# A change to a kernel

A Trainium2 kernel in Tile. Each change is traced through the code before it is run; then its result is given, and at the end why.

## The inputs

From the reference program:

~~~python
D_MODEL = 1024
BATCH = 1
SEQ = 256
DEPTH = 1
MIX_WIDTH = 256
CONV_K = 3
GMLP_GROUPS = 4
GMLP_CHUNK = 128
HEAD_DIM = 64
SB_HEADS = MIX_WIDTH // HEAD_DIM
FOX_HEADS = MIX_WIDTH // HEAD_DIM
Q_BLOCK = 128
N_BRANCH = 4
FFN_HIDDEN = -(-8 * D_MODEL // (3 * 256)) * 256
EPS = 1e-6
IN_SPLIT_SIZES = (MIX_WIDTH, MIX_WIDTH, MIX_WIDTH, 2 * MIX_WIDTH, MIX_WIDTH, MIX_WIDTH, MIX_WIDTH,
                  MIX_WIDTH, MIX_WIDTH, MIX_WIDTH, FOX_HEADS, N_BRANCH * D_MODEL)
N_IN = sum(IN_SPLIT_SIZES)
GRID_W = 64
CTX_LEN = 256
N_HEADS = 8
HEAD_DIM_2 = D_MODEL // 16
QK_W = N_HEADS * 2 * HEAD_DIM_2
V_W = N_HEADS * 2 * HEAD_DIM_2
ATTN_SCALE = HEAD_DIM_2 ** -0.5
ROT_FREQS = HEAD_DIM_2 // 4
ROPE_BASE = 10000.0
LAMBDA_STD = 0.1
F_GROUPS = 4
F_GROUP_DIM = D_MODEL // 8
F_W = F_GROUPS * F_GROUP_DIM
Q_OFF = 0
K_OFF = Q_OFF + QK_W
V_OFF = K_OFF + QK_W
F_OFF = V_OFF + V_W
GA_OFF = F_OFF + F_W
GF_OFF = GA_OFF + D_MODEL
PROJ_W = GF_OFF + D_MODEL
N_GROUPS = 4
def setup_inputs(seed=0):
    out = dict(first_inputs(seed))
    for name, value in second_inputs(seed + 1).items():
        if name != "x":
            out[name + "_2"] = value
    return out
def setup_inputs(seed=0):
    import zlib
    import numpy as np
    out = dict(_drawn_inputs(seed))
    spreads = {}
    factors = {'gmlp_ln_g': 5.027,
     'gmlp_ln_b': 8.0,
     'fox_q_norm_g': 7.164,
     'fox_k_norm_g': 6.886,
     'b_mod_2': 3.91,
     'norm1_g_2': 8.0,
     'norm2_g_2': 7.775,
     'lam_q1_2': 64.0,
     'lam_k1_2': 64.0,
     'lam_q2_2': 6.037,
     'lam_k2_2': 5.57,
     'subln_g_2': 8.0,
     'b_router_group_2': 8.0,
     'b_router_expert_2': 8.0,
     'final_g_2': 8.15}
    for name, (base, spread) in spreads.items():
        noise = np.random.default_rng([zlib.crc32(name.encode()), seed]).standard_normal(out[name].shape)
        drawn = base * np.exp(spread * noise) if base else spread * noise
        out[name] = __import__('jax').numpy.asarray(drawn.astype(out[name].dtype))
    for name, factor in factors.items():
        out[name] = (out[name] * factor).astype(out[name].dtype)
    return out
~~~

## The kernel

This version passes the check below. Parts that the changes do not touch are left out, as marked.

~~~python
import math
from contextlib import ExitStack
import numpy as np
import concourse.bass as bass
import concourse.tile as tile
from concourse import mybir
F32 = mybir.dt.float32
F32R = mybir.dt.float32r
BF = mybir.dt.bfloat16
I32 = mybir.dt.int32
AF = mybir.ActivationFunctionType
OP = mybir.AluOpType
AX = mybir.AxisListType
PSUM = bass.MemoryType.PSUM
EPS = 1e-6
D = 1024
# ... lines 17 to 23 stand in the diff
    parts = []
    parts.append(np.eye(128))
    parts.append((p[None, :] < p[:, None]).astype(np.float64))
    parts.append((p[:, None] <= p[None, :]).astype(np.float64))
    fm = float(np.finfo(np.float32).max)
    parts.append(np.where(p[None, :] <= p[:, None], fm, -fm))
    parts.append(np.broadcast_to(np.arange(CAP)[None, :], (128, CAP)))
    parts.append((p[:, None] < p[None, :]).astype(np.float64))
    ad = 2 * np.pi * ((p[:, None] * p[None, :]) % 128) / 128
    parts.append(np.concatenate([np.cos(ad), np.sin(ad)], 1) / math.sqrt(128))
# ... lines 34 to 42 left out
    ac = ((tok % 64).astype(f32)[:, None] * inv[None, :]).astype(np.float64)
    cos = np.concatenate([np.cos(ar), np.cos(ar), np.cos(ac), np.cos(ac)], 1)
    sin = np.concatenate([-np.sin(ar), np.sin(ar), -np.sin(ac), np.sin(ac)], 1)
    rp = np.stack([cos, sin], 1).reshape(2, 128, 128).transpose(1, 0, 2).reshape(128, 256)
    parts.append(rp)
    offs = np.cumsum([0] + [a.shape[1] for a in parts])
    return np.ascontiguousarray(np.concatenate(parts, 1).astype(np.float32)), [int(o) for o in offs]
CONST, COFF = host_consts()
def bc_rows(ap, n):
    return bass.AP(tensor=ap.tensor, offset=ap.offset, ap=[[0, 128], [1, n]])
def body(tc, ins, consts, out, dbg=None, cap=CAP):
    nc = tc.nc
    ctx = ExitStack()
    E = ctx.enter_context
    g = {k: v for k, v in ins.items()}
# ... lines 58 to 64 stand in the diff
        return ap.bitcast(F32)
    def A4():
        return pa.tile([128, 512], F32, name="acc")
    def X4(parts=128):
        return px.tile([128, 512], F32, name="aux")
    def show(name, t):
        if name in dbg:
            nc.sync.dma_start(dbg[name], t)
    mm = nc.tensor.matmul
    def ka(x, k):
        return x[k // 4][:, k % 4] if isinstance(x, list) else x[:, k]
    def ta(x, t):
        return x[t] if isinstance(x, list) else x[:, t]
    def act(o, i, f=AF.Copy, **k):
        nc.scalar.activation(o, i, f, **k)
    tt = nc.vector.tensor_tensor
    ts = nc.vector.tensor_scalar
    stt = nc.vector.scalar_tensor_tensor
    def split(src, hi, lo, scale=None):
        if scale is None:
            act(hi, src)
            tt(lo, src, f32(hi), op=OP.subtract)
        else:
# ... lines 88 to 124 stand in the diff
    nc.gpsimd.memset(mhalf, -0.5)
    ones = cst.tile([128, 128], F32, name="ones")
    nc.gpsimd.memset(ones, 1.0)
    def rsqrt(dst, src):
# ... lines 129 to 149 stand in the diff
            p = X4()
            for t in range(2):
                nc.tensor.transpose(p[:, t * 128:t * 128 + 128], xn[t][:, kt * 128:kt * 128 + 128], ident)
            if B is None:
                split(p[:, :256], ka(hi, kt), ka(lo, kt), scale=A(kt))
            else:
                y = T("yT", [128, 256], bufs=2)
                ts(y, p[:, :256], A(kt), B(kt), op0=OP.mult, op1=OP.add)
                split(y, ka(hi, kt), ka(lo, kt))
        own.close()
    more = []
    turn = [0]
    prio = [0]
    class W:
        def __init__(self, rv, width, pool_lo=()):
            a = rv.shape[1]
            self.sa = max(1, 1024 // width)
            self.h, self.l = [], []
            for i, a0 in enumerate(range(0, a, self.sa)):
                n = min(self.sa, a - a0)
                h = hl.tile([128, 1024], F32R, name="wh")
                l = hl.tile([128, 1024], F32R, name="wl")
                h = h[:, :n * width].rearrange("p (a n) -> p a n", a=n)
                l = l[:, :n * width].rearrange("p (a n) -> p a n", a=n)
                act(h, rv[:, a0:a0 + n])
                (nc.gpsimd if i in pool_lo else nc.vector).tensor_tensor(l, rv[:, a0:a0 + n], f32(h), op=OP.subtract)
                self.h.append(h)
                self.l.append(l)
        def __call__(self, k, cs=slice(None)):
            i, r = divmod(k, self.sa)
            return self.h[i][:, r, cs], self.l[i][:, r, cs]
# ... lines 181 to 190 stand in the diff
            if not split_:
                return rv
            return W(rv, width, pool_lo)
    def mm3(ps, L, R, start, stop):
        (lh, ll), (rh, rl) = L, R
        mm(ps, lh, rh, start=start, stop=False, skip_group_check=True)
        mm(ps, lh, rl, start=False, stop=False, skip_group_check=True)
        mm(ps, ll, rh, start=False, stop=stop, skip_group_check=True)
    def kview(ap):
        return ap.rearrange("(k p) n -> p k n", p=128)
    def tok_proj(X, view, specs, width, nk=8, ptile=A4):
        xh, xl = X
        ps = [ptile() for _ in range(2)]
        kt = 0
        per = 2048 // width if width in (256, 512, 1024) else 4
# ... lines 206 to 216 stand in the diff
        xh, xl = X
        ps = [ptile() for _ in range(2)]
        for kt in range(0, nk, 4):
            w_ = wload([(view[:, kt:kt + 4, c0:c0 + 512], 0)], 512)
            for k in range(4):
                for j in range(4):
                    js = slice(j * 128, j * 128 + 128)
                    mm3(ps[j // 2][:, (j % 2) * 256:(j % 2) * 256 + 256], w_(k, js),
                        (ka(xh, kt + k), ka(xl, kt + k)), kt + k == 0 and j % 2 == 0, kt + k == nk - 1)
        return ps
    wm = g["w_mod_2"][0].rearrange("(p k) n -> p k n", k=8)
    csil = cst.tile([128, 2, 8], F32, name="csil")
    ctmp = cst.tile([128, 2, 8], F32, name="ctmp")
    nc.scalar.dma_start(csil[:, 0], g["c_2"][0].rearrange("(p k) -> p k", k=8))
    nc.scalar.dma_start(csil[:, 1], g["c_ctx_2"].rearrange("(p k) -> p k", k=8))
    act(ctmp, csil, AF.Tanh, scale=0.5)
    stt(csil, ctmp, 1.0, csil, op0=OP.add, op1=OP.mult)
    ts(csil, csil, 0.5, None, op0=OP.mult)
    G12 = []
    mods = {}
# ... lines 237 to 243 stand in the diff
        for v in range(2 if ch < 4 else 1):
            if ch < 4:
                ac = T("ac", [128, 512])
            else:
                if ch % 2 == 0:
                    acp[0] = T("ac", [128, 2, 512])
# ... lines 250 to 287 stand in the diff
        nc.scalar.dma_start(lnb[:, 0], bc_rows(g["gmlp_ln_g"], 256))
        nc.scalar.dma_start(lnb[:, 1], bc_rows(g["gmlp_ln_b"], 256))
        qkg = T("qkg", [128, 2, 64])
        nc.scalar.dma_start(qkg[:, 0], bc_rows(g["fox_q_norm_g"], 64))
        nc.scalar.dma_start(qkg[:, 1], bc_rows(g["fox_k_norm_g"], 64))
        ts(qkg[:, 0], qkg[:, 0], 0.125, None, op0=OP.mult)
        bfb = T("bfb", [128, 4])
        nc.scalar.dma_start(bfb, bc_rows(g["fox_forget_b"], 4))
# ... lines 296 to 301 left out
        yT = [(T(f"yh{i}", [128, 2, S], F32R), T(f"yl{i}", [128, 2, S], F32R)) for i in range(4)]
        wcT = T("wcT", [128, 4, 128])
        p = X4()
        for i in range(4):
            nc.tensor.transpose(p[:, i * 128:i * 128 + 128], wsp[:, i], ident)
        tt(wcT, p.rearrange("p (g t) -> p g t", g=4), caus[:, None, :].to_broadcast([128, 4, 128]), op=OP.mult)
        ps = feat_proj(X, wv, 1280)
        sqT = T("sqT", [128, 2, S])
# ... lines 310 to 312 left out
        ps = tok_proj(X, wv, [(1792, 512, 0)], 512)
# ... lines 314 to 369 left out
        ps = tok_proj(X, wv, [(2304, 512, 0)], 512)
# ... lines 371 to 374 left out
        ps = tok_proj(X, wv, [(1024, 256, 0), (2816, 4, 256)], 260)
# ... lines 376 to 390 left out
        act(nab, nab, AF.Ln, bias=1.0)
        lf = T("lf", [128, 2, 4])
        stt(lf, fx, 0.0, nab, op0=OP.min, op1=OP.subtract)
# ... lines 394 to 424 left out
        def fox(h):
# ... lines 426 to 439 left out
            act(w[:, 0:128], w[:, 0:128], AF.Exp, bias=m[:, 2:3], accum_out=m[:, 4:5])
            act(w[:, 128:384], w[:, 128:384], AF.Exp, bias=m[:, 3:4], accum_out=m[:, 5:6])
            r = T("fr", [128, 2], bufs=2)
            nc.vector.reciprocal(r, m[:, 4:6])
            ts(w[:, 0:128], w[:, 0:128], r[:, 0:1], None, op0=OP.mult)
            ts(w[:, 128:384], w[:, 128:384], r[:, 1:2], None, op0=OP.mult)
            pvT(w, "f", h)
        for j in range(2):
            fox(2 * j)
            fox(2 * j + 1)
            pv("f", j, fvv, yT[3])
        gelu2(vv, vv, [128, 2, 256])
        ts(vv, vv, 0.5, None, op0=OP.mult)
# ... lines 453 to 456 left out
            nc.vector.bn_aggr(mv[:, t], st[:, t, 0:nc.vector.BN_STATS_DIM])
        ts(mv[:, :, 1], mv[:, :, 1], EPS, None, op0=OP.add)
        rv_ = T("rv_", [128, 2])
        rsqrt(rv_, mv[:, :, 1])
        for t in range(2):
# ... lines 462 to 467 stand in the diff
        act(cb, ps[0].rearrange("p (j t) -> p j t", j=2))
        act(cc, ps[1].rearrange("p (j t) -> p j t", j=2))
        ps = feat_proj(X, wv, 512)
        xc = T("xc", [128, 2, S + 2])
        nc.gpsimd.memset(xc[:, :, 0:2], 0.0)
        tt(xc[:, :, 2:S + 2], cc, ps[0].rearrange("p (j t) -> p j t", j=2), op=OP.mult)
        u2 = T("u2", [128, 2, S])
        gelu2(ps[1].rearrange("p (j t) -> p j t", j=2), u2, [128, 2, 256])
        for j in range(2):
            o = cc[:, j]
            ts(o, xc[:, j, 0:S], col("w_conv", 0 + j), None, op0=OP.mult)
            stt(o, xc[:, j, 1:S + 1], col("w_conv", 2 + j), o, op0=OP.mult, op1=OP.add)
            stt(o, xc[:, j, 2:S + 2], col("w_conv", 4 + j), o, op0=OP.mult, op1=OP.add)
        tt(cc, cc, cb, op=OP.mult)
        split(cc, yT[0][0], yT[0][1])
        for t in range(2):
            p = X4()
            for j in range(2):
                o = j * 256
                mm(p[:, o:o + 256], vv[:, t, j * 128:j * 128 + 128], wcT[:, 2 * j:2 * j + 2].rearrange("p g t -> p (g t)"), start=j == 0, stop=False, skip_group_check=True)
                mm(p[:, o:o + 256], ones[0:1, :], bsr[:, o:o + 256], start=False, stop=True, skip_group_check=True)
# ... lines 489 to 506 left out
        def branch(n, gts, first):
            wb = g["w_branch"][0, n].rearrange("(k p) m -> p k m", p=128)
            w_ = wload([(wb, 0)], 1024)
            for q in range(4):
                p = A4()
                for e in range(2):
                    m = 2 * q + e
                    for k in range(2):
                        mm3(p[:, e * 256:e * 256 + 256], w_(k, slice(m * 128, m * 128 + 128)),
                            (yT[n][0][:, k], yT[n][1][:, k]), e == 0 and k == 0, k == 1)
                pv_ = p.rearrange("p (e t) -> p e t", e=2)
                gs = gts[q // 2][:, q % 2 * 2:q % 2 * 2 + 2]
                ms_ = mg[:, 2 * q:2 * q + 2]
                if first:
                    stt(ms_, gs, 1.0, pv_, op0=OP.add, op1=OP.mult)
                else:
                    stt(gs, gs, 1.0, pv_, op0=OP.add, op1=OP.mult)
                    tt(ms_, ms_, gs, op=OP.add)
        order = (2, 3, 0, 1)
        gts = out_gates(order[0])
        for i, n in enumerate(order):
# ... lines 528 to 535 stand in the diff
        wo = kview(g["w_out"][0])
        for c in range(2):
            ps = tok_proj((mgh, mgl), wo, [(c * 512, 512, 0)], 512)
# ... lines 539 to 558 stand in the diff
            n = int(np.prod(shape[1:])) * 4
# ... lines 560 to 575 stand in the diff
            kc.append(T("kc", [128, 4, S]))
            for i in range(2):
                act(kc[c][:, 2 * i:2 * i + 2], ps[i].rearrange("p (j t) -> p j t", j=2))
        def ctx_values(c):
            ps = tok_proj((ch_, cl_), w2v, [(2048 + c * 512, 512, 0)], 512)
            vcx.append(T("vc", [128, 2, 512]))
            for t in range(2):
                act(vcx[c][:, t], ps[t])
        norm_T(xt, "f", lambda k: col("norm_ffn_g", k), None, xh, xl, T)
        fi = kview(g["w_ffn_in"][0])
        fo = kview(g["w_ffn_out"][0])
        FH = 2816
        acc = [A4() for _ in range(4)]
        def ffn_in(c):
            gp, up = X4(), X4()
            for kt in range(0, 8, 4):
                w_ = wload([(fi[:, kt:kt + 4, c * 256:c * 256 + 256], 0),
                                (fi[:, kt:kt + 4, FH + c * 256:FH + c * 256 + 256], 256)], 512)
                for k in range(4):
                    for j in range(4):
                        js = slice(j * 128, j * 128 + 128)
                        mm3((gp, up)[j // 2][:, (j % 2) * 256:(j % 2) * 256 + 256], w_(k, js),
                            (ka(xh, kt + k), ka(xl, kt + k)), kt + k == 0 and j % 2 == 0, kt + k == 7)
            th = T("th", [128, 512])
# ... lines 600 to 605 left out
        def ffn_out(c, H):
            hh, hlo = H
            w_ = wload([(fo[:, 2 * c:2 * c + 2, :], 0)], 1024)
            for k in range(2):
                for t in range(2):
                    ks = slice(k * 256 + t * 128, k * 256 + t * 128 + 128)
                    for n in range(2):
                        ns = slice(n * 512, n * 512 + 512)
                        mm3(acc[2 * t + n], (hh[:, ks], hlo[:, ks]), w_(k, ns),
                            c == 0 and k == 0, c == 10 and k == 1)
        H = ffn_in(0)
        for c in range(11):
# ... lines 618 to 620 left out
            if c < 8:
                mod_acc(4 + c, T)
        for t in range(2):
            for n in range(2):
                tt(xt[:, t, n * 512:n * 512 + 512], xt[:, t, n * 512:n * 512 + 512], acc[2 * t + n], op=OP.add)
        show("h2", xt)
        for c in range(2):
# ... lines 628 to 634 stand in the diff
            return ckb[:, COFF[i] - COFF[C_DD]:COFF[i + 1] - COFF[C_DD]]
        lv = T("lv", [128, 4, 64])
        for i, nm in enumerate(("lam_q1_2", "lam_k1_2", "lam_q2_2", "lam_k2_2")):
            nc.scalar.dma_start(lv[:, i], bc_rows(g[nm], 64))
        ls = T("ls", [128, 3])
        lsc = T("lsc", [128, 64])
        for i in range(2):
            stt(lsc, lv[:, 2 * i], 1.0, lv[:, 2 * i + 1], op0=OP.mult, op1=OP.mult, accum_out=ls[:, i:i + 1])
        act(ls[:, 0:2], ls[:, 0:2], AF.Exp)
        lam0 = 0.8 - 0.6 * math.exp(-0.3 * 0)
        ts(ls[:, 2:3], ls[:, 0:1], lam0, None, op0=OP.add)
        nlam = T("nlam", [128, 1])
        tt(nlam, ls[:, 1:2], ls[:, 2:3], op=OP.subtract)
        norm_T(xt, "1", lambda k: c1(A1, k), lambda k: modc[:, k:k + 1], xh, xl, T)
        rope = cb_(C_ROPE).rearrange("p (t c d) -> p t c d", t=2, c=2)
        def rope_T(ps, name):
            dst = T(name, [128, 4, S])
            for t in range(2):
# ... lines 653 to 655 left out
                tt(xr.rearrange("p (h d) -> p h d", d=64), pv4, rope[:, t, 0][:, None, :].to_broadcast([128, 8, 64]), op=OP.mult)
# ... lines 657 to 670 left out
        def attend(h, qT, kT, vl):
            j = h % 4
            aT = T("aT", [128, 4, S])
            for t in range(2):
                e_ = []
                st_ = T("sst", [128, 8], bufs=2)
# ... lines 677 to 701 left out
            for t in range(2):
                pv_ = p[:, t * 128:t * 128 + 128]
# ... lines 704 to 717 left out
        ps = feat_proj(X, w2v, 3072)
# ... lines 719 to 766 left out
        yh = [T("yh", [128, 4, S], F32R) for _ in range(2)]
        yl = [T("yl", [128, 4, S], F32R) for _ in range(2)]
        for c in range(2):
            ps = feat_proj(X, wa, c * 512)
            for i in range(2):
                s2 = slice(2 * i, 2 * i + 2)
                g1_, g2_ = ga[c][:, s2], gf[c][:, s2]
                stt(g1_, g1_, 1.0, ps[i].rearrange("p (j t) -> p j t", j=2), op0=OP.add, op1=OP.mult)
                tt(g1_, g1_, g2_, op=OP.add)
                split(g1_, yh[c][:, s2], yl[c][:, s2], scale=0.5)
        wo2 = kview(g["w_out_2"][0])
        for c in range(2):
            ps = tok_proj((yh, yl), wo2, [(c * 512, 512, 0)], 512)
            for t in range(2):
                cs = slice(c * 512, c * 512 + 512)
                m_ = T("mo", [128, 512])
                tt(m_, ps[t], G1[:, cs], op=OP.mult)
                tt(xt[:, t, cs], xt[:, t, cs], m_, op=OP.add)
    show("x1", xt)
    NE, EH = 16, 512
    with tc.tile_pool(name="moe", bufs=1, reuse_waits="tile") as mo:
        def T(name, shape, dt=F32, bufs=1, tag=""):
# ... lines 789 to 822 stand in the diff
        def first_max(l, n, nm):
            m = T(nm + "m", [128, 2])
            nc.vector.reduce_max(m, l, axis=AX.X)
            c = T(nm + "c", [128, 2, n])
            ib = iota[:, None, 0:n].to_broadcast([128, 2, n])
            tt(c, l, m[:, :, None].to_broadcast([128, 2, n]), op=OP.is_equal)
            ts(c, c, -99.0, 99.0, op0=OP.mult, op1=OP.add)
            tt(c, c, ib, op=OP.add)
            ix = T(nm + "i", [128, 2])
            nc.vector.tensor_reduce(ix, c, axis=AX.X, op=OP.min)
            tt(c, ib, ix[:, :, None].to_broadcast([128, 2, n]), op=OP.is_equal)
            return m, c
        mg_, G = first_max(lg, 4, "rg")
        eg = T("eg", [128, 2, 4])
        tt(eg, lg, mg_[:, :, None].to_broadcast([128, 2, 4]), op=OP.subtract)
# ... lines 838 to 841 left out
        Gb = G[:, :, :, None].to_broadcast([128, 2, 4, 4])
        pen = T("pen", [128, 2, 4])
        ts(pen, G, 1e30, -1e30, op0=OP.mult, op1=OP.add)
# ... lines 845 to 859 left out
        tt(sel, O1, O2, op=OP.add)
# ... lines 861 to 863 left out
        tt(gate, gate, O2, op=OP.add)
# ... lines 865 to 875 left out
        nc.vector.tensor_copy(trib, cc_(C_TRIS))
        oneb = T("oneb", [128, 128], BF)
        nc.gpsimd.memset(oneb, 1.0)
        p = X4()
        mm(p[:, 0:16], trib, selb[:, 0], start=True, stop=True, skip_group_check=True)
        mm(p[:, 16:32], oneb, selb[:, 0], start=False, stop=False, skip_group_check=True)
        mm(p[:, 16:32], trib, selb[:, 1], start=False, stop=True, skip_group_check=True)
        mm(p[:, 32:48], oneb, selb[:, 0], start=False, stop=False, skip_group_check=True)
        mm(p[:, 32:48], oneb, selb[:, 1], start=False, stop=True, skip_group_check=True)
        rk = cst.tile([128, 2, 16], F32, name="rk")
        stt(rk, p[:, 0:32].rearrange("p (t e) -> p t e", t=2), 1.0, sel, op0=OP.add, op1=OP.mult)
        ts(rk, rk, -1.0, None, op0=OP.add)
        cnt = T("cnt", [128, 1])
        nc.vector.reduce_max(cnt, p[:, 32:48], axis=AX.X)
        cnti = cst.tile([128, 1], I32, name="cnti")
        nc.vector.tensor_copy(cnti, cnt)
        identb = T("identb", [128, 128], BF)
        nc.vector.tensor_copy(identb, ident)
        if cap < CAP:
# ... lines 895 to 900 stand in the diff
            sl = T("sl", [128, 2, 4, CAP], F32R, bufs=2)
            for t in range(2):
# ... lines 903 to 920 stand in the diff
                for f in range(2):
                    for t in range(2):
                        o = f * 256 + t * 128
                        nc.tensor.transpose(p[:, o:o + 128], slb[:, t, e + f].rearrange("p a s -> p (a s)"), identb)
                act(st_[:, e:e + 2], p.rearrange("p (f t) -> p f t", f=2))
            p = X4()
            for e in range(4):
                for t in range(2):
# ... lines 929 to 953 stand in the diff
            return th
        def down(e, th, Q):
            w2 = kview(g["w_exp_down_2"][0, e])
# ... lines 957 to 974 stand in the diff
                split(Y[n], yh_, yl_, scale=Q[2][:, e % 4:e % 4 + 1])
                for t in range(2):
                    L = Q[1][:, e % 4, t * 128:t * 128 + 128]
# ... lines 978 to 987 stand in the diff
        for t in range(2):
            for n in range(2):
                cs = slice(n * 512, n * 512 + 512)
                m_ = T("mo2", [128, 512], bufs=2, tag="yeh")
                tt(m_, acc[2 * t + n], G2[:, cs], op=OP.mult)
                tt(xt[:, t, cs], xt[:, t, cs], m_, op=OP.add)
    cv = nc.values_load(cnti[0:1, 0:1], min_val=0, max_val=256)
    with tc.If(cv > cap):
        with tc.tile_pool(name="ovf", bufs=1) as op_:
            go = op_.tile([128, 2, 16], F32, name="go")
            ts(go, rk, float(cap), None, op0=OP.is_ge)
            tt(go, go, gate, op=OP.mult)
            xf = op_.tile([128, 2, D], F32, name="xf")
            yT_ = op_.tile([128, 8, S], F32, name="yTo")
            for t in range(2):
                tt(xf[:, t], f32(xnh[:, t]), f32(xnl[:, t]), op=OP.add)
            for kt in range(8):
# ... lines 1005 to 1011 stand in the diff
                w2 = kview(g["w_exp_down_2"][0, e])
                GU = []
                for w in (w1, w3):
                    ps = [A4(), A4()]
                    for kt in range(0, 8, 4):
                        wt = wload([(w[:, kt:kt + 4], 0)], 512, split_=False)
                        for k in range(4):
                            for j in range(4):
                                mm(ps[j // 2][:, (j % 2) * 256:(j % 2) * 256 + 256], wt[:, k, j * 128:j * 128 + 128], yT_[:, kt + k],
                                   start=kt + k == 0 and j % 2 == 0, stop=kt + k == 7, skip_group_check=True)
                    GU.append(ps)
                hd_ = op_.tile([128, 4, S], F32, name="hdo")
                for i in range(2):
                    hv = hd_[:, 2 * i:2 * i + 2].rearrange("p a t -> p (a t)")
                    act(hv, GU[0][i], AF.Tanh, scale=0.5)
                    stt(hv, hv, 1.0, GU[0][i], op0=OP.add, op1=OP.mult)
                    stt(hv, hv, 0.5, GU[1][i], op0=OP.mult, op1=OP.mult)
                Y = [X4() for _ in range(4)]
                for kt in range(0, 4, 2):
                    wt = wload([(w2[:, kt:kt + 2], 0)], 1024, split_=False)
# ... lines 1032 to 1046 left out
    rs = rms_rstd(xt, "o", oo)
# ... lines 1048 to 1073 left out
~~~

## The check

Each version is built for the chip and then run in the instruction-level simulator with its race detector on. The run must end, and the outputs must be finite and agree with the reference within bounds. A version can fail by a data race, a semaphore race, a deadlock, NaN or inf, wrong values, a read of memory that it has not written, or a refusal by the build. The simulator fills memory that was never written with NaN and refuses most reads of bytes that still belong to an earlier tile. Tile gives a tile its slot at its first write; tiles of one tag take their slots in the order in which the code first writes them, while other ready work may be reordered; a deadlock over slots is found when the kernel is built.

## Change 1, to the kernel above

~~~diff
--- before.py
+++ after.py
@@ -17,7 +17,6 @@
 S = 256
 CAP = 64
 PRIO = 1200
-POOL_LO = {(0, 4): (1,), (2, 0): (1,)}
 C_IDENT, C_STRICT, C_CAUS, C_MIN, C_IOTA, C_TRIS, C_DD, C_CN, C_SN, C_ROPE = range(10)
 def host_consts():
     p = np.arange(128)
@@ -58,7 +57,7 @@
     dbg = dbg or {}
     cst = E(tc.tile_pool(name="cst", bufs=1))
     raw = E(tc.tile_pool(name="raw", bufs=4))
-    hl = E(tc.tile_pool(name="hl", bufs=6))
+    hl = E(tc.tile_pool(name="hl", bufs=4))
     pa = E(tc.tile_pool(name="pa", bufs=4, space=PSUM))
     px = E(tc.tile_pool(name="px", bufs=4, space=PSUM))
     def f32(ap):
@@ -88,37 +87,39 @@
             act(hi, src, scale=scale)
             stt(lo, src, scale, f32(hi), op0=OP.mult, op1=OP.subtract)
     xt = cst.tile([128, 2, D], F32, name="xt")
-    for t in range(2):
-        nc.sync.dma_start(xt[:, t], g["x"][0, t * 128:t * 128 + 128])
     ck = cst.tile([128, COFF[C_DD]], F32, name="ck")
-    nc.scalar.dma_start(ck, consts[:, :COFF[C_DD]])
+    with tc.high_priority(offset=4 * PRIO):
+        for t in range(2):
+            nc.sync.dma_start(xt[:, t], g["x"][0, t * 128:t * 128 + 128])
+        nc.sync.dma_start(ck, consts[:, :COFF[C_DD]])
     def cc_(i):
         return ck[:, COFF[i]:COFF[i + 1]]
-    ident = cc_(C_IDENT)
-    strict = cc_(C_STRICT)
-    caus = cc_(C_CAUS)
-    minm = cc_(C_MIN)
-    rows = cst.tile([48, 128], F32, name="rows")
-    rows2 = cst.tile([48, 128], F32, name="rows2")
-    rlist = [("norm_mix_g", 8), ("norm_ffn_g", 8), ("norm1_g_2", 8), ("norm2_g_2", 8), ("w_conv", 6), ("subln_g_2", 1)]
-    roff, r0 = {}, 0
-    for nm, n in rlist:
-        ap = g[nm][0]
-        src = ap.rearrange("k (j c) -> (k j) c", c=128) if nm == "w_conv" else ap.rearrange("(j c) -> j c", c=128)
-        nc.scalar.dma_start(rows[r0:r0 + n], src)
-        roff[nm] = r0
-        r0 += n
-    nc.scalar.dma_start(rows2, g["b_mod_2"][0].rearrange("(j c) -> j c", c=128))
-    NR = r0
-    cols = cst.tile([128, NR], F32, name="cols")
-    pt = X4()
-    nc.tensor.transpose(pt[:, :NR], rows[:NR, :], ident[:NR, :NR])
-    nc.vector.tensor_copy(cols, pt[:, :NR])
-    modc = cst.tile([128, 64], F32, name="modc")
-    pt = X4()
-    nc.tensor.transpose(pt[:, :48], rows2, ident[:48, :48])
-    nc.vector.tensor_copy(modc[:, 0:48], pt[:, :48])
-    nc.vector.tensor_copy(modc[:, 48:64], pt[:, :16])
+    with tc.high_priority(offset=4 * PRIO):
+        ident = cc_(C_IDENT)
+        strict = cc_(C_STRICT)
+        caus = cc_(C_CAUS)
+        minm = cc_(C_MIN)
+        rows = cst.tile([48, 128], F32, name="rows")
+        rows2 = cst.tile([48, 128], F32, name="rows2")
+        rlist = [("norm_mix_g", 8), ("norm_ffn_g", 8), ("norm1_g_2", 8), ("norm2_g_2", 8), ("w_conv", 6), ("subln_g_2", 1)]
+        roff, r0 = {}, 0
+        for nm, n in rlist:
+            ap = g[nm][0]
+            src = ap.rearrange("k (j c) -> (k j) c", c=128) if nm == "w_conv" else ap.rearrange("(j c) -> j c", c=128)
+            nc.sync.dma_start(rows[r0:r0 + n], src)
+            roff[nm] = r0
+            r0 += n
+        nc.scalar.dma_start(rows2, g["b_mod_2"][0].rearrange("(j c) -> j c", c=128))
+        NR = r0
+        cols = cst.tile([128, NR], F32, name="cols")
+        pt = X4()
+        nc.tensor.transpose(pt[:, :NR], rows[:NR, :], ident[:NR, :NR])
+        nc.vector.tensor_copy(cols, pt[:, :NR])
+        modc = cst.tile([128, 64], F32, name="modc")
+        pt = X4()
+        nc.tensor.transpose(pt[:, :48], rows2, ident[:48, :48])
+        nc.vector.tensor_copy(modc[:, 0:48], pt[:, :48])
+        nc.vector.tensor_copy(modc[:, 48:64], pt[:, :16])
     def col(nm, j):
         return cols[:, roff[nm] + j:roff[nm] + j + 1]
     mhalf = cst.tile([128, 32], F32, name="mhalf")
@@ -129,21 +130,25 @@
         nc.gpsimd.tensor_tensor(dst, src, mhalf[:, :src.free_size()].rearrange("p (a b) -> p a b", b=src.shape[-1]) if len(src.shape) == 3 else mhalf[:, :src.shape[-1]], op=OP.pow)
     def rms_rstd(src, nm, junk):
         ss = cst.tile([128, 2], F32, name="ss" + nm)
-        for t in range(2):
-            act(ta(junk, t), ta(src, t), AF.Square, accum_out=ss[:, t:t + 1])
+        act(ta(junk, 0), ta(src, 0), AF.Square, accum_out=ss[:, 0:1])
+        stt(ta(junk, 1), ta(src, 1), 1.0, ta(src, 1), op0=OP.mult, op1=OP.mult, accum_out=ss[:, 1:2])
         ms = cst.tile([128, 2], F32, name="ms" + nm)
         ts(ms, ss, 1.0 / D, EPS, op0=OP.mult, op1=OP.add)
         rs = cst.tile([128, 2], F32, name="rs" + nm)
         rsqrt(rs, ms)
         return rs
-    def norm_T(src, nm, A, B, hi, lo, T=None):
+    def norm_T(src, nm, A, B, hi, lo, T=None, inplace=False):
         own = ExitStack()
         if T is None:
             pool = own.enter_context(tc.tile_pool(name="nrm", bufs=1, reuse_waits="tile"))
             def T(name, shape, dt=F32, bufs=2):
                 return pool.tile(shape, dt, name=name, bufs=bufs)
-        xn = [T("xn", [128, D]) for _ in range(2)]
-        rs = rms_rstd(src, nm, xn)
+        if inplace:
+            xn = src
+            rs = rms_rstd(src, nm, [T("mw", [128, D]) for _ in range(2)])
+        else:
+            xn = [T("xn", [128, D]) for _ in range(2)]
+            rs = rms_rstd(src, nm, xn)
         for t in range(2):
             ts(xn[t], ta(src, t), rs[:, t:t + 1], None, op0=OP.mult)
         for kt in range(8):
@@ -181,10 +186,10 @@
     def wload(parts, width, split_=True, pool_lo=()):
         a = parts[0][0].shape[1]
         with tc.high_priority(offset=prio[0]):
-            pools = [raw] * 4 + more
+            pools = [lambda: raw.tile([128, 2048], F32, name="raw")] * 4 + more
             pool = pools[turn[0] % len(pools)]
             turn[0] += 1
-            r = pool.tile([128, 2048], F32, name="raw")
+            r = pool()
             rv = r[:, :a * width].rearrange("p (a n) -> p a n", a=a)
             for ap, c0 in parts:
                 nc.sync.dma_start(rv[:, :, c0:c0 + ap.shape[2]], ap)
@@ -206,11 +211,13 @@
         while kt < nk:
             n = min(per, nk - kt)
             w_ = wload([(view[:, kt:kt + n, c0:c0 + w], o) for c0, w, o in specs], width)
-            for k in range(n):
-                for t in range(2):
-                    s = slice(t * 128, t * 128 + 128)
-                    mm3(ps[t][:, :width], (ka(xh, kt + k)[:, s], ka(xl, kt + k)[:, s]), w_(k),
-                        kt + k == 0, kt + k == nk - 1)
+            ks = [(k, t) for k in range(n) for t in range(2)]
+            if kt + n == nk:
+                ks.sort(key=lambda x: x[1])
+            for k, t in ks:
+                s = slice(t * 128, t * 128 + 128)
+                mm3(ps[t][:, :width], (ka(xh, kt + k)[:, s], ka(xl, kt + k)[:, s]), w_(k),
+                    kt + k == 0, kt + k == nk - 1)
             kt += n
         return ps
     def feat_proj(X, view, c0, nk=8, ptile=A4):
@@ -237,7 +244,7 @@
     acp = [None]
     def mod_acc(ch, T):
         rr = []
-        n = 1 if ch < 4 else 2
+        n = 2
         for kt in range(0, 8, n):
             rr.append(T("mw", [128, n, 512]))
             nc.sync.dma_start(rr[-1], wm[:, kt:kt + n, ch * 512:ch * 512 + 512])
@@ -250,38 +257,51 @@
                 ac = acp[0][:, ch % 2]
             for k in range(8):
                 if k == 0:
-                    ts(ac, rr[0][:, 0], csil[:, v, 0:1], None, op0=OP.mult)
+                    act(ac, rr[0][:, 0], scale=csil[:, v, 0:1])
                 else:
-                    stt(ac, rr[k // n][:, k % n], csil[:, v, k:k + 1], ac, op0=OP.mult, op1=OP.add)
+                    nc.gpsimd.scalar_tensor_tensor(ac, rr[k // n][:, k % n], csil[:, v, k:k + 1], ac, op0=OP.mult, op1=OP.add)
             mods[ch, v] = ac
     def mod_fin(ch, T):
         for v in range(2 if ch < 4 else 1):
             ac = mods.pop((ch, v))
-            p = X4()
-            if ch in (4, 5, 10, 11):
-                G = G12[ch // 8][:, (ch % 2) * 512:(ch % 2) * 512 + 512]
+            if ch >= 4:
+                G = G12[ch // 2 - 2][:, (ch % 2) * 512:(ch % 2) * 512 + 512]
                 nc.scalar.dma_start(G, bc_rows(g["b_mod_2"][0, ch * 512:ch * 512 + 512], 512))
+                p = X4()
                 mm(p, ones, ac, start=True, stop=True)
                 tt(G, G, p, op=OP.add)
-            else:
+            if ch < 4 or 6 <= ch < 10:
+                p = X4()
                 for j in range(4):
                     nc.tensor.transpose(p[:, j * 128:j * 128 + 128], ac[:, j * 128:j * 128 + 128], ident)
                 o = v * 48 + ch * 4
                 md = T("md", [128, 4], bufs=2)
                 nc.vector.tensor_reduce(md, p.rearrange("p (j k) -> p j k", j=4), axis=AX.X, op=OP.add)
                 tt(modc[:, o:o + 4], modc[:, o:o + 4], md, op=OP.add)
+    def acol(nm, o, dst):
+        stt(dst, modc[:, o:o + 8], 1.0, cols[:, roff[nm]:roff[nm] + 8], op0=OP.add, op1=OP.mult)
+    A1 = cst.tile([128, 8], F32, name="A1")
+    AC = cst.tile([128, 8], F32, name="AC")
+    A2c = cst.tile([128, 8], F32, name="A2c")
+    def c1(t, j):
+        return t[:, j:j + 1]
     xh = cst.tile([128, 8, S], F32R, name="xh")
     xl = cst.tile([128, 8, S], F32R, name="xl")
     X = (xh, xl)
-    norm_T(xt, "m", lambda k: col("norm_mix_g", k), None, xh, xl)
+    with tc.high_priority(offset=3 * PRIO):
+        norm_T(xt, "m", lambda k: col("norm_mix_g", k), None, xh, xl)
     prio[0] = PRIO
     wv = kview(g["w_in"][0])
+    w2v = kview(g["w_in_2"][0])
+    cx_ = E(tc.tile_pool(name="cx", bufs=1))
+    ch_ = cx_.tile([128, 8, S], F32R, name="ch")
+    cl_ = cx_.tile([128, 8, S], F32R, name="cl")
     with tc.tile_pool(name="mix", bufs=1, reuse_waits="tile") as mx:
         def T(name, shape, dt=F32, bufs=1):
             n = int(np.prod(shape[1:])) * 4
             if 1536 < n <= 2080 and name != "ac":
                 return mx.tile(shape, dt, name=name, tag="m2", bufs=15)
-            if name == "ac":
+            if name in ("ac", "mw", "ct"):
                 return mx.tile(shape, dt, name=name, bufs=2)
             return mx.tile(shape, dt, name=name, bufs=bufs)
         lnb = T("lnb", [128, 2, 256])
@@ -462,6 +482,9 @@
             ts(vv[:, t], vv[:, t], mv[:, t, 0:1], rv_[:, t:t + 1], op0=OP.subtract, op1=OP.mult)
             tt(vv[:, t], vv[:, t], lnb[:, 0], op=OP.mult)
             tt(vv[:, t], vv[:, t], lnb[:, 1], op=OP.add)
+        for i in range(4):
+            mod_acc(i, T)
+            mod_fin(i, T)
         ps = feat_proj(X, wv, 0)
         cb = T("cb", [128, 2, S])
         cc = T("cc", [128, 2, S])
@@ -528,8 +551,12 @@
             gts2 = out_gates(order[i + 1]) if i < 3 else None
             branch(n, gts, i == 0)
             gts = gts2
-            mod_acc(i, T)
-            mod_fin(i, T)
+        acol("norm1_g_2", 8, A1)
+        acol("norm1_g_2", 56, AC)
+        ct = [T("ct", [128, D]) for _ in range(2)]
+        for t in range(2):
+            nc.scalar.dma_start(ct[t], g["ctx_2"][0, t * 128:t * 128 + 128])
+        norm_T(ct, "c", lambda k: c1(AC, k), lambda k: modc[:, 48 + k:49 + k], ch_, cl_, T, inplace=True)
         mgh, mgl = xh, xl
         for q in range(4):
             split(mg[:, 2 * q:2 * q + 2], mgh[:, 2 * q:2 * q + 2], mgl[:, 2 * q:2 * q + 2], scale=0.5)
@@ -539,20 +566,11 @@
             for t in range(2):
                 tt(xt[:, t, c * 512:c * 512 + 512], xt[:, t, c * 512:c * 512 + 512], ps[t], op=OP.add)
     show("h1", xt)
-    def acol(nm, o, dst):
-        stt(dst, modc[:, o:o + 8], 1.0, cols[:, roff[nm]:roff[nm] + 8], op0=OP.add, op1=OP.mult)
-    A1 = cst.tile([128, 8], F32, name="A1")
-    AC = cst.tile([128, 8], F32, name="AC")
-    A2 = cst.tile([128, 8], F32, name="A2")
-    acol("norm1_g_2", 8, A1)
-    acol("norm1_g_2", 56, AC)
-    def c1(t, j):
-        return t[:, j:j + 1]
     post = E(tc.tile_pool(name="post", bufs=1, reuse_waits="tile"))
-    G1 = post.tile([128, D], F32, name="G1")
-    G2 = post.tile([128, D], F32, name="G2")
-    G12 += [G1, G2]
-    w2v = kview(g["w_in_2"][0])
+    G1, G2 = [post.tile([128, D], F32, name=n) for n in ("G1", "G2")]
+    BA = post.tile([128, 2, D], F32, name="BA")
+    B2, A2 = BA[:, 0], BA[:, 1]
+    G12 += [G1, B2, A2, G2]
     hd2 = tc.tile_pool(name="att", bufs=1, reuse_waits="tile")
     with hd2 as at:
         def T(name, shape, dt=F32, bufs=1):
@@ -560,16 +578,10 @@
             if n > 4096:
                 return at.tile(shape, dt, name=name, tag="t8", bufs=1)
             if n > 2048:
-                return at.tile(shape, dt, name=name, tag="t4", bufs=16)
+                return at.tile(shape, dt, name=name, tag="t4", bufs=14)
             if n > 1024:
                 return at.tile(shape, dt, name=name, tag="t2", bufs=7)
             return at.tile(shape, dt, name=name, bufs=bufs)
-        ch_ = [T("ch_", [128, 4, S], F32R) for _ in range(2)]
-        cl_ = [T("cl_", [128, 4, S], F32R) for _ in range(2)]
-        ct = [T("ct", [128, D]) for _ in range(2)]
-        for t in range(2):
-            nc.scalar.dma_start(ct[t], g["ctx_2"][0, t * 128:t * 128 + 128])
-        norm_T(ct, "c", lambda k: c1(AC, k), lambda k: modc[:, 48 + k:49 + k], ch_, cl_, T)
         kc, vcx = [], []
         for c in range(2):
             ps = feat_proj((ch_, cl_), w2v, 1024 + c * 512)
@@ -628,7 +640,11 @@
             ctx_values(c)
         for c in range(4, 12):
             mod_fin(c, T)
-        acol("norm2_g_2", 32, A2)
+        more += [lambda n=n: cx_.tile([128, 2048], F32R, name=n).bitcast(F32) for n in ("ch", "cl")]
+        acol("norm2_g_2", 32, A2c)
+        g2b = T("g2b", [128, D])
+        nc.scalar.dma_start(g2b, bc_rows(g["norm2_g_2"], D))
+        stt(A2, A2, 1.0, g2b, op0=OP.add, op1=OP.mult)
         ckb = at.tile([128, COFF[-1] - COFF[C_DD]], F32, name="ckb", bufs=1)
         nc.scalar.dma_start(ckb, consts[:, COFF[C_DD]:])
         def cb_(i):
@@ -789,34 +805,38 @@
             return mo.tile(shape, dt, name=name, bufs=bufs, tag=tag)
         xnh = xh.rearrange("p (t k) s -> p t (k s)", t=2)
         xnl = xl.rearrange("p (t k) s -> p t (k s)", t=2)
-        xn = [T("xn", [128, D], bufs=2) for _ in range(2)]
-        rs = rms_rstd(xt, "2", xn)
-        for t in range(2):
-            ts(xn[t], xt[:, t], rs[:, t:t + 1], None, op0=OP.mult)
-            split(xn[t], xnh[:, t], xnl[:, t])
-        def B2(k):
-            return modc[:, 24 + k:25 + k]
         wr = T("wr", [128, 8, 20])
         nc.scalar.dma_start(wr[:, :, 0:4], g["w_router_group_2"][0].rearrange("(k p) n -> p k n", p=128))
         nc.scalar.dma_start(wr[:, :, 4:20], g["w_router_expert_2"][0].rearrange("(k p) n -> p k n", p=128))
         brow = T("brow", [128, 20])
         nc.scalar.dma_start(brow[:, 0:4], bc_rows(g["b_router_group_2"], 4))
         nc.scalar.dma_start(brow[:, 4:20], bc_rows(g["b_router_expert_2"], 16))
-        pl = X4()
+        urgent = tc.high_priority(offset=2 * PRIO)
+        urgent.__enter__()
+        xn = T("xn", [128, 2, D], bufs=3, tag="xg")
+        xn = [xn[:, t] for t in range(2)]
+        rs = rms_rstd(xt, "2", xn)
+        for t in range(2):
+            ts(xn[t], xt[:, t], rs[:, t:t + 1], None, op0=OP.mult)
+        pl = A4()
         for kt in range(8):
-            p = X4()
+            p = A4()
             for t in range(2):
                 nc.tensor.transpose(p[:, t * 128:t * 128 + 128], xn[t][:, kt * 128:kt * 128 + 128], ident)
-            y = T("yT", [128, 256], bufs=2)
-            ts(y, p[:, :256], c1(A2, kt), B2(kt), op0=OP.mult, op1=OP.add)
-            mm(pl[:20, :256], wr[:, kt], y, start=kt == 0, stop=kt == 7)
-        lT = T("lT", [20, S])
-        act(lT, pl[:20, :256])
-        p = X4()
-        for t in range(2):
-            nc.tensor.transpose(p[:, t * 20:t * 20 + 20], lT[:, t * 128:t * 128 + 128], ident[:20, :20])
+            y = T("yT", [128, 256], bufs=3)
+            act(y, p[:, :256], AF.Identity, scale=c1(A2c, kt), bias=modc[:, 24 + kt:25 + kt])
+            for t in range(2):
+                mm(pl[:, t * 20:t * 20 + 20], y[:, t * 128:t * 128 + 128], wr[:, kt], start=kt == 0 and t == 0, stop=kt == 7, skip_group_check=True)
+        for t in range(2):
+            y = T("ym", [128, D], bufs=2, tag="slT")
+            tt(y, xn[t], A2, op=OP.mult)
+            tt(y, y, B2, op=OP.add)
+            act(xnh[:, t], y)
+            modulated = tt(xnl[:, t], y, f32(xnh[:, t]), op=OP.subtract)
+        more.append(lambda: post.tile([128, 2048], F32, name="BA"))
+        more.append(lambda: T("rawx", [128, 2048]))
         rt = T("rt", [128, 2, 20])
-        tt(rt, p[:, :40].rearrange("p (t n) -> p t n", t=2), brow[:, None, :].to_broadcast([128, 2, 20]), op=OP.add)
+        tt(rt, pl[:, :40].rearrange("p (t n) -> p t n", t=2), brow[:, None, :].to_broadcast([128, 2, 20]), op=OP.add)
         show("rt", rt)
         lg, le = rt[:, :, 0:4], rt[:, :, 4:20]
         iota = cc_(C_IOTA)
@@ -895,6 +915,7 @@
             ov = T("ov", [128, 2, 16])
             ts(ov, rk, float(cap), 1000.0, op0=OP.is_ge, op1=OP.mult)
             tt(rk, rk, ov, op=OP.add)
+        urgent.__exit__(None, None, None)
         def gather(q):
             es = slice(4 * q, 4 * q + 4)
             slb = T("slb", [128, 2, 4, 2, CAP], BF, bufs=2)
@@ -903,18 +924,16 @@
                 for a in range(2):
                     tt(slb[:, t, :, a], iota[:, None, :].to_broadcast([128, 4, CAP]), rk[:, t, es][:, :, None].to_broadcast([128, 4, CAP]), op=OP.is_equal)
                 act(sl[:, t], slb[:, t, :, 0])
-            xg = [T("xg", [128, 8, 2, CAP], F32R, bufs=6) for _ in range(4)]
+            xg = [T("xg", [128, 8, 2, 2, CAP], F32R, bufs=3) for _ in range(2)]
             for kt in range(8):
                 p = X4()
-                n = 0
-                for part in (xnh, xnl):
+                for a, part in enumerate((xnh, xnl)):
                     for t in range(2):
-                        mm(p[:, 0:256], part[:, t, kt * 128:kt * 128 + 128], sl[:, t].rearrange("p e s -> p (e s)"), start=n == 0, stop=n == 3)
-                        n += 1
-                y = T("yT", [128, 256], bufs=2)
-                ts(y, p[:, :256], c1(A2, kt), B2(kt), op0=OP.mult, op1=OP.add)
-                for e in range(4):
-                    split(y[:, e * CAP:e * CAP + CAP], xg[e][:, kt, 0], xg[e][:, kt, 1])
+                        mm(p[:, a * 256:a * 256 + 256], part[:, t, kt * 128:kt * 128 + 128], sl[:, t].rearrange("p e s -> p (e s)"),
+                           start=a == 0 and t == 0, stop=t == 1, skip_group_check=True)
+                pv_ = p.rearrange("p (a f e s) -> p f e a s", a=2, f=2, e=2)
+                act(xg[0][:, kt], pv_[:, 0])
+                copied = nc.vector.tensor_copy(xg[1][:, kt], pv_[:, 1])
             st_ = T("slT", [128, 4, S], F32R, bufs=2)
             for e in range(0, 4, 2):
                 p = px.tile([128, 512], BF, name="aux")
@@ -929,25 +948,25 @@
                     mm(p[:, 3 * e:3 * e + 3], slb[:, t, e].rearrange("p a s -> p (a s)"), g3[:, t, 4 * q + e], start=e == 0 and t == 0, stop=t == 1, skip_group_check=True)
             gsl = T("gsl", [128, 4], bufs=2)
             nc.vector.reduce_sum(gsl, p[:, 0:12].rearrange("p (e c) -> p e c", c=3), axis=AX.X)
-            return xg, st_, gsl
-        acc = [A4() for _ in range(4)]
-        def gate_up(e, Q):
+            return xg, st_, gsl, copied
+        def gate_up(e, Q, after=None):
             GU = []
             for i, nm in enumerate(("w_exp_gate_2", "w_exp_up_2")):
                 w = kview(g[nm][0, e])
                 p = X4()
                 for kt in range(0, 8, 4):
-                    w_ = wload([(w[:, kt:kt + 4], 0)], 512, pool_lo=POOL_LO.get((i, kt), ()))
+                    with tc.issue_after(after[min(2 * i + kt // 4, 1)].ins) if after else ExitStack():
+                        w_ = wload([(w[:, kt:kt + 4], 0)], 512)
                     for k in range(4):
-                        L = Q[0][e % 4][:, kt + k].rearrange("p a s -> p (a s)")
+                        L = Q[0][e % 4 // 2][:, kt + k, e % 2].rearrange("p a s -> p (a s)")
                         wh, wl = w_(k)
                         mm(p, L, wh, start=kt + k == 0, stop=False)
                         mm(p, L, wl, start=False, stop=kt + k == 7)
-                s_ = T("gus", [64, 512], bufs=4)
+                s_ = T("gus", [128, 512], bufs=4)[0:64]
                 act(s_, p[64:128])
                 tt(s_, s_, p[0:64], op=OP.add)
                 GU.append(s_)
-            th = T("eth", [64, 512], bufs=2)
+            th = T("eth", [128, 512], bufs=2)[:64]
             act(th, GU[0], AF.Tanh, scale=0.5)
             stt(th, th, 1.0, GU[0], op0=OP.add, op1=OP.mult)
             stt(th, th, 0.5, GU[1], op0=OP.mult, op1=OP.mult)
@@ -957,18 +976,23 @@
             p = X4()
             for k in range(4):
                 nc.tensor.transpose(p[:, k * 64:k * 64 + 64], th[:, k * 128:k * 128 + 128], ident[:64, :64])
-            hT = T("hT", [128, 4, 2, CAP], F32R, bufs=2)
-            split(p[:, 0:256].rearrange("p (k s) -> p k s", k=4), hT[:, :, 0], hT[:, :, 1])
+            hT = T("hT", [128, 2, 2, CAP], F32R, bufs=2)
+            split(p[:, 0:128].rearrange("p (k s) -> p k s", k=2), hT[:, :, 0], hT[:, :, 1])
+            hN = T("hN", [128, 2, CAP], bufs=2)
+            act(hN, p[:, 128:256].rearrange("p (k s) -> p k s", k=2))
             Y = [X4(), X4()]
-            for kt in range(0, 4, 2):
-                w_ = wload([(w2[:, kt:kt + 2], 0)], 1024, pool_lo=POOL_LO.get((2, kt), ()))
-                for k in range(2):
-                    L = hT[:, kt + k].rearrange("p a s -> p (a s)")
-                    for n in range(2):
-                        ns = slice(n * 512, n * 512 + 512)
-                        wh, wl = w_(k, ns)
-                        mm(Y[n], L, wh, start=kt + k == 0, stop=False)
-                        mm(Y[n], L, wl, start=False, stop=kt + k == 3)
+            wa_ = wload([(w2[:, 0:2], 0)], 1024)
+            wb_ = wload([(w2[:, 2:4], 0)], 1024, split_=False)
+            for k in (0, 2, 3, 1):
+                for n in range(2):
+                    ns = slice(n * 512, n * 512 + 512)
+                    if k < 2:
+                        L = hT[:, k].rearrange("p a s -> p (a s)")
+                        wh, wl = wa_(k, ns)
+                        mm(Y[n], L, wh, start=k == 0, stop=False, skip_group_check=True)
+                        mm(Y[n], L, wl, start=False, stop=k == 1, skip_group_check=True)
+                    else:
+                        mm(Y[n][:64], hN[:, k - 2], wb_[:, k - 2, ns], start=False, stop=False, skip_group_check=True)
             for n in range(2):
                 yh_ = T("yeh", [128, 512], F32R, bufs=2)
                 yl_ = T("yel", [128, 512], F32R, bufs=2)
@@ -978,10 +1002,12 @@
                     mm(acc[2 * t + n], L, yh_, start=e == 0, stop=False)
                     mm(acc[2 * t + n], L, yl_, start=False, stop=e == NE - 1)
         Qs = {0: gather(0)}
-        th = gate_up(0, Qs[0])
+        th = gate_up(0, Qs[0], (modulated, Qs[0][3]))
+        acc = [A4() for _ in range(4)]
         for e in range(NE):
             if e % 4 == 2 and e + 2 < NE:
-                Qs[e // 4 + 1] = gather(e // 4 + 1)
+                with tc.issue_after(Qs[e // 4][3].ins):
+                    Qs[e // 4 + 1] = gather(e // 4 + 1)
             th2 = gate_up(e + 1, Qs[(e + 1) // 4]) if e + 1 < NE else None
             down(e, th, Qs[e // 4])
             th = th2
@@ -1005,7 +1031,7 @@
                 p = X4()
                 for t in range(2):
                     nc.tensor.transpose(p[:, t * 128:t * 128 + 128], xf[:, t, kt * 128:kt * 128 + 128], ident)
-                ts(yT_[:, kt], p[:, :256], c1(A2, kt), B2(kt), op0=OP.mult, op1=OP.add)
+                act(yT_[:, kt], p[:, :256])
             for e in range(NE):
                 w1 = kview(g["w_exp_gate_2"][0, e])
                 w3 = kview(g["w_exp_up_2"][0, e])
~~~

### Trace

1. Hunks in order.
 - `POOL_LO` is removed. `hl` goes from 6 to 4 buffers per tag (`wh`, `wl`).
 - Setup loads and the `cols`/`modc` transposes move under `high_priority`, and several DMAs move to the sync queue.
 - `rms_rstd` puts half 1 on VectorE. `norm_T` gains `inplace`.
 - `wload` calls functions instead of pools. `tok_proj` sorts its last chunk by `t`.
 - `mod_acc` loads pairs of k (`mw`, 4096 bytes) and uses ScalarE plus GpSimd. `mod_fin` fills the four entries of `G12`.
 - `ch_`/`cl_` move to pool `cx`. The context norm moves into `mix`.
 - `post` gains `BA`. Tag `t4` goes from 16 to 14.
 - `more` gains `ch` and `cl`, then `BA` and `rawx`.
 - Router logits are computed directly in `pl`. Activations are modulated before the gather.
 - `xg` becomes 2 tiles per gather with 3 slots. `issue_after` edges are added.
 - `down` runs half of k in fp32. The overflow path drops its modulation.

2. Does `hl` with 4 slots starve? A `W` of 4×512 or 2×1024 has `sa` = 2 or 1, so it makes 2 `wh` and 2 `wl`. Width 256 with 8 k has `sa` = 4, again 2. Width 260 has `sa` = 3, pieces 3 and 1. No weight needs more than 2 of 4 slots. `down` splits only `wa_`. This closes.

3. `tok_proj` sort: at nk=8, width 512, the first chunk runs k=0..3 with t alternating. The last chunk has kt=4 and order (4..7, t=0), then (4..7, t=1). Each `ps[t]` is its own bank. Start falls at kt+k=0 and stop at 7. With one chunk (width 256), each t still begins at k=0. It closes.

4. `mw` in `mix`: can two slots deadlock four tiles? DMA 0 and DMA 1 take both slots. DMA 2 needs tile 0 free, which needs k=0,1 of both v=0 and v=1. In program order v=0, k=4 comes before v=1, k=0, and k=4 needs tile 2. But v=1, k=0 writes the second `ac` slot (`name in ("ac", "mw", "ct")`, bufs=2) and depends on nothing from v=0 past its k=0, so it is ready work that can go ahead. Tile 1 frees the same way after k=2,3, then tiles 2 and 3 land. `mod_fin(i, T)` consumes both `ac` tiles before the next chunk first writes them. No cycle exists.

5. The new engine operands there: `act(ac, rr[0][:, 0], scale=csil[:, v, 0:1])` is a Copy with a [P,1] scale, as `split(Y[n], ..., scale=Q[2][...])` also uses. `nc.gpsimd.scalar_tensor_tensor` has only SBUF operands, so the no-PSUM rule holds. The Trainium skill does not list this opcode for GpSimd. From k=2 on, each Pool step reads in `ac` the partition its own core wrote.

6. `mod_fin` indices: ch 4,5 → G12[0]=G1; 6,7 → 1=B2; 8,9 → 2=A2; 10,11 → 3=G2. The column form covers 6..9, so `modc[24:32]` (shift) and `[32:40]` (scale) are filled. `A2c` then uses offset 32. `stt(A2, A2, 1.0, g2b, ...)` gives (scale+1)·g, and `g2b` is DMAed just before. The row and column forms agree.

7. The context norm in `mix`: `acol` for A1 and AC runs after all four `mod_fin`. `ct` has two slots, the junk is two `mw` tiles of 4096 bytes, and `ts(xn[t], ta(src,t), ...)` runs in place at the same index. `ka(hi, kt)` on the non-list `ch_` gives `[:, kt]`, and `feat_proj((ch_, cl_), ...)` reads the same form. `ch_` is 8·256·4 = 8192 bytes, equal to the later `[128, 2048]` tile, whose first write waits for the release of `ch_`. It closes.

8. `t4` with 14 slots: six earlier users (two `ch_`, two `cl_`, two `ct`) and the context `xn` pair are gone, while two slots were removed. During the FFN, 2 kc, 2 vc, 4 ac and 4 mw make 12, and the norm's `xn` pair reaches 14. The attention phase's total cannot be formed, since those lines are left out.

9. Router: `pl[:, t*20:t*20+20]` takes y (128×128 tokens) against `wr[:, kt]` (128×20). Start is set only at kt=0, t=0. It clears the bank's bits, so kt=0, t=1 overwrites its own columns and later ones add. This is the Trainium skill's PSUM idiom of one `first_mm` per bank with disjoint columns. Transposes use other A4 banks. `acc` is now taken after `pl` is read, so four `pa` slots suffice.

10. Gather: `p[:, 0:256]` gets hi and `[256:512]` gets lo, with start only at a=0, t=0, the same idiom. 512 = a2·f2·e2·s64, and `pv_[:, 0]` is (e,a,s), equal to `xg[0][:, kt]`. `L` picks `e % 4 // 2` and `e % 2`, then (a s)=128 columns. The one-hot selection of hi keeps the rounded value. Empty slots now give 0 rather than the shift, and no token selects them.

11. `xg` slots: xn takes one and gather 0 takes two. Gather 1 (at e=2) takes xn's slot and that of gather 0's first tile, whose last readers are gate_up(0) and gate_up(1), already traced. Gather 2 (e=6) takes gather 0's second tile (gate_up(3) came at e=2) and gather 1's first (gate_up(5) at e=4). Gather 3 repeats this. No starvation follows. The `issue_after` targets `modulated` and `Qs[0][3]` do not depend on any weight split of `gate_up`, so those edges form no cycle.

12. `down`: order k=0,2,3,1. k=0 starts all 128 rows. k=2,3 add fp32 products `hN`·`wb_` to rows 0..63, whose bits are set. k=1 closes. `hT` covers k 0,1 and `hN` covers k 2,3. Rows 64..127 keep only the lo product, which k 2,3 do not need, because fp32 carries the whole value.

13. `more` in the overflow path: `more.append(lambda: T("rawx", [128, 2048]))` draws from pool `mo`, and `with tc.If(cv > cap)` stands after that `with` has closed. With 8 entries, 96 overflow loads hit `rawx` 12 times, and no printed line trims `more`. Does its memory meet `ovf`? Tags first met before `rawx` in `mo`: xg 3·8192 = 24576, yT 3072, slT 8192, wr 640, together at least 36480 bytes. The printed `ovf` tiles are go 128, xf 8192, yTo 8192, hdo 4096, about 20608. If slots lie in tag order from the same base, they do not meet. Neither that layout nor the treatment of a closed pool is settled by the code, so this stays a risk and not a finding.

14. `BA` reuse: the readers `tt(y, xn[t], A2)` and `tt(y, y, B2)` are traced before the lambda is appended. The overflow path reads modulated `xnh + xnl` and only copies, so it needs neither. `G2` is a separate tile.

15. Weighing: every indexed change agrees and no certain fault was found. The riskiest new access is `rawx` after its pool closes, partly closed by the byte sums of step 13. Behind it come the GpSimd opcode and the reduced `t4`. The forecast is a pass, with real doubt centred on step 13.

Verdict before the run: it passes the check (chance of passing: 60 in 100).

### Result

The version was refused by the build.

~~~text
ValueError: I-872: Engine Pool is invalid for TensorScalarPtr instruction. Must be DVE. A scalar_tensor_tensor runs only on the Vector engine (DVE), and the compiler refuses the program. Use nc.vector.scalar_tensor_tensor
  line 1097, in kernel: body(tc, args, cap, out)
  line 486, in body: mod_acc(i, T)
  line 262, in mod_acc: nc.gpsimd.scalar_tensor_tensor(ac, rr[k // n][:, k % n], csil[:, v, k:k + 1], ac, op0=OP.mult, op1=OP.add)
~~~

## Trying a fix

The build refuses `nc.gpsimd.scalar_tensor_tensor` in `mod_acc`: the message calls the instruction TensorScalarPtr, names Engine Pool as invalid and requires DVE. Change 1 set this off by moving the accumulation for k=1 to 7 from `stt`, the kernel's alias of `nc.vector.scalar_tensor_tensor`, to GpSimd. The call at line 486, `mod_acc(i, T)` with i=0, reaches it first, at v=0, k=1. Step 5 of the trace checked the operands' memory but left the opcode's engine open. A repair has to put the fused multiply-add on VectorE. Splitting it into two GpSimd instructions would need a scratch tile and an intermediate result, so restoring `stt` in this one branch is smaller. The ScalarE start at k=0, the paired `mw` loads and the new position of `mod_acc` stay. No other printed GpSimd line calls this operation.

~~~diff
--- before.py
+++ after.py
@@ -260,5 +260,5 @@
                     act(ac, rr[0][:, 0], scale=csil[:, v, 0:1])
                 else:
-                    nc.gpsimd.scalar_tensor_tensor(ac, rr[k // n][:, k % n], csil[:, v, k:k + 1], ac, op0=OP.mult, op1=OP.add)
+                    stt(ac, rr[k // n][:, k % n], csil[:, v, k:k + 1], ac, op0=OP.mult, op1=OP.add)
             mods[ch, v] = ac
     def mod_fin(ch, T):
~~~

`stt` uses the engine the message demands and computes the same sum over the same eight k, with no new tile. The two `mw` slots can still turn over, because v=1, k=0 to 3 needs only the first two loads. The build stopped while tracing, so it may have hidden later faults: the space total of `mix` with `mw`, `ct` and `cx`, the 14 slots of `t4`, or `rawx` taken after `moe` closes. A pass is more likely than not. Chance of passing: 68 in 100.

The patched version was refused by the build.

~~~text
AssertionError: assertion failed: !self.released
  line 1043, in body: wt = wload([(w[:, kt:kt + 4], 0)], 512, split_=False)
  line 192, in wload: r = pool()
  line 837, in <lambda>: more.append(lambda: T("rawx", [128, 2048]))
  line 805, in T: return mo.tile(shape, dt, name=name, bufs=bufs, tag=tag)
~~~

### A second try, on top of the first

The first fault is gone: tracing now passes `mod_acc` and reaches the overflow path. Another fault, which it hid, now shows; step 13 of the trace named it as a risk. The message says that a pool was already released when `wload` called the lambda of `rawx`, which calls `mo.tile`. Change 1 appended that lambda to `more`, and the list outlives `with tc.tile_pool(name="moe", ...) as mo:`. The overflow loads stand after that block, and `pools[turn[0] % len(pools)]` still rotates over eight entries. A repair can drop this entry once the block has closed. `rawx` is the last printed append, so one `more.pop()` before `cv = nc.values_load(...)` does it, and the expert loop keeps its extra buffer. The entries `ch`, `cl` and `BA` belong to `cx` and `post`, opened through `E` and still open.

~~~diff
--- before.py
+++ after.py
@@ -1018,4 +1018,5 @@
                 tt(m_, acc[2 * t + n], G2[:, cs], op=OP.mult)
                 tt(xt[:, t, cs], xt[:, t, cs], m_, op=OP.add)
+    more.pop()
     cv = nc.values_load(cnti[0:1, 0:1], min_val=0, max_val=256)
     with tc.If(cv > cap):
~~~

After the pop, `pools` holds seven entries, all from pools still open, and `turn[0]` is taken modulo the new length, so no overflow load can reach `mo`. The risk left is a left-out line that appends to `more`, and whatever the build finds once tracing ends: space for `cx`, `mix` and `moe`, a slot deadlock over `mw` or `t4`, or an ordering cycle. Tracing got as far as the overflow loads, which favours a pass. Chance of passing: 76 in 100.

The patched version passed the check.

The run confirms that both refusals are gone and that the build finds no slot deadlock; the patched version was not run on a chip. The patch cures both faults. It gives up GpSimd's share of the accumulation and keeps the rest, `rawx` in the expert loop included. A GpSimd `tensor_tensor` add of a product formed elsewhere would keep the additions there. For `rawx`, a pool that stays open, with room for the tile, would serve too.

## Why change 1 failed

Two rules decide the case, and both come from the build's messages. `scalar_tensor_tensor` runs on VectorE alone, and the operands' shapes, memories and dtypes play no part in that. Before the change every printed call of it went through `stt`, which is bound to VectorE.

A pool also hands out no tile once its `with` block has closed, even through a function kept in a list. Before the change no printed entry of `more` named the MoE pool, and `wload` drew its tiles from pools still open.

On a chip. The build refuses this version, so no program exists and nothing reaches a chip.

The trace in hindsight. Step 5 went wrong. It named the deciding call and the open question of the opcode, then closed on memory and partitions alone. The printed code gave a warning: the printed GpSimd compute calls were `memset` and `tensor_tensor`, and none carried a [P,1] pointer scalar. That alone does not prove the refusal, but this new pairing of instruction and engine had no support and should have ranked first.

Step 15 ranked `rawx` above it. That doubt was sound too: once the first fault was gone, the build refused the very draw that step 13 questioned. Step 13 had the facts, a closed pool and eight entries with nothing trimmed, but left them as a risk. Its byte sums could not settle the matter, since the refusal comes when the tile is asked for, before memory is laid out. Step 4, which found no deadlock over `mw`, holds in the patched version. Step 8 counts the two `vc` tiles during the FFN, but the printed call of `ctx_values` comes after it, so that count does not follow the code; the slip has no part in either refusal.

To carry over. When a change moves an instruction to another engine, check that the engine accepts that instruction before checking its operands; legal memories and partitions do not make it legal there. A `scalar_tensor_tensor` has to stay on VectorE. When a list keeps functions that draw tiles, check that each one's pool is still open at the last place that calls it.
